# A change to a kernel

A Trainium2 kernel in Tile for eight cores. Each change is traced through the code before it is run; then its result is given, and at the end why.

## The inputs

From the reference program:

~~~python
D_MODEL = 1024
BATCH = 1
SEQ = 2048
DEPTH = 1
D_MIX = D_MODEL
N_GROUPS = 4
GROUP = D_MIX // N_GROUPS
HEAD_DIM = 64
LRU_BLOCKS = GROUP // HEAD_DIM
LRU_BLOCK_DIM = GROUP // LRU_BLOCKS
LRU_CONV = 4
LRU_C = 8.0
SC_CONV = 3
FOX_HEADS = GROUP // HEAD_DIM
NSA_HEADS = GROUP // HEAD_DIM
CMP_LEN = 32
CMP_STRIDE = 16
CMP_HIDDEN = 128
SLC_BLOCK = 64
SLC_TOPK = 16
WINDOW = 512
Q_BLOCK = 128
REL_BUCKETS = 32
REL_MAX_DIST = 128
D_FF = ((8 * D_MODEL // 3 + 255) // 256) * 256
NEG_INF = -1e30
BIG = 1e30
RMS_EPS = 1e-6
C_LRU_X = 0
C_LRU_G = C_LRU_X + GROUP
C_SC_B = C_LRU_G + GROUP
C_SC_C = C_SC_B + GROUP
C_SC_X = C_SC_C + GROUP
C_FOX_Q = C_SC_X + GROUP
C_FOX_K = C_FOX_Q + GROUP
C_FOX_V = C_FOX_K + GROUP
C_FOX_F = C_FOX_V + GROUP
C_NSA_Q = C_FOX_F + FOX_HEADS
C_NSA_KV = C_NSA_Q + GROUP
C_NSA_G = C_NSA_KV + 6 * HEAD_DIM
N_IN = C_NSA_G + 3 * NSA_HEADS
kernel_name = "hymba_style_hybrid_lru_conv_fox_nsa"
~~~

The reference program's inputs, by name, type and shape, before any split over the cores:

~~~text
x: bfloat16 [1, 2048, 1024]
norm_mix: bfloat16 [1, 1024]
w_in: bfloat16 [1, 1024, 2704]
lru_conv_w: bfloat16 [1, 4, 256]
lru_conv_b: bfloat16 [1, 256]
lru_w_gates: bfloat16 [1, 2, 4, 64, 64]
lru_b_gates: bfloat16 [1, 2, 256]
lru_lambda: bfloat16 [1, 256]
sc_conv_w: bfloat16 [1, 3, 256]
fox_f_bias: bfloat16 [1, 4]
fox_qk_norm: bfloat16 [1, 2, 64]
nsa_qk_norm: bfloat16 [1, 4, 64]
nsa_cmp_pos: bfloat16 [1, 2, 32, 64]
nsa_cmp_w1: bfloat16 [1, 2, 32, 64, 128]
nsa_cmp_w2: bfloat16 [1, 2, 128, 64]
nsa_gate_bias: bfloat16 [1, 12]
rel_bias: bfloat16 [32, 4]
out_norm: bfloat16 [1, 4, 256]
w_out: bfloat16 [1, 1024, 1024]
norm_ffn: bfloat16 [1, 1024]
w_gate_up: bfloat16 [1, 1024, 5632]
w_down: bfloat16 [1, 2816, 1024]
~~~

## The kernel

This version passes the check below. Parts that the changes do not touch are left out, as marked.

~~~python
import math
import numpy as np
import ml_dtypes
import concourse.bass as bass
from concourse import mybir
F32 = mybir.dt.float32
F16 = mybir.dt.float16
BF16 = mybir.dt.bfloat16
AF = mybir.ActivationFunctionType
OP = mybir.AluOpType
AX = mybir.AxisListType
DBG = None
SEQ, DM, NIN, DFF = 2048, 1024, 2704, 2816
EPS = 1e-6
MASK = -30000.0
NEG = -1e30
T_COMP, T_CMP, T_LRU, T_SC, T_P1 = 6, 9, 4, 12, 2
ONE2 = float(np.array([0x3C003C00], np.uint32).view(np.float32)[0])
def input_shard_spec():
    return {}
def _bucket(d):
    d = np.maximum(d, 0)
    f = (np.log(np.maximum(d, 1).astype(np.float32) / np.float32(16)) / np.float32(math.log(8.0))
         * np.float32(16)).astype(np.int32)
    return np.where(d < 16, d, np.minimum(16 + f, 31))
def _consts():
# ... lines 27 to 76 left out
    E = np.zeros((32, 8, 16, 16), np.float16)
# ... lines 78 to 90 left out
        for hp in range(2):
# ... lines 92 to 98 left out
    return dict(qc=qc, one=one, c32=c32, cm16=cm16, near=near.astype(bf), oh2=oh2.reshape(33, 144).astype(bf), sh=sh,
                E=E.reshape(32, 2048), f32s=f32s, bfs=bfs, id16=np.eye(128, dtype=np.float16),
                gsel=gsel.reshape(12, 768).astype(np.float16))
def kernel(tc, ins, outs):
    nc = tc.nc
    V, S, G, T, Y = nc.vector, nc.scalar, nc.gpsimd, nc.tensor, nc.sync
    C = _consts()
    H = {}
# ... lines 107 to 112 left out
    GRP = [list(range(8))]
    def dump(name, ap, shape=None, dt=None):
        if DBG is None:
            return
        d = nc.dram_tensor("dbg_" + name, list(ap.shape), ap.dtype)
        DBG[name] = "dbg_" + name
        Y.dma_start(out=d[:], in_=ap)
    def ins_of(r):
        return getattr(r, "ins", None) or getattr(r, "instruction", None) or r
    def act(o, i, f, **kw):
        return S.activation(o, i, f, **kw)
    with tc.sbuf_pool(name="pp", bufs=1) as P, tc.sbuf_pool(name="wr", bufs=5) as W8, \
            tc.sbuf_pool(name="wk", bufs=2) as K, tc.sbuf_pool(name="ov", bufs=1) as OV, \
            tc.psum_pool(name="ps", bufs=1) as PS:
        def ov(off, shape, dt, name):
            return OV.tile(shape, dt, name=name, offset=off)
        def k1(shape, dt=F32, name="w1k"):
            return K.tile(shape, dt, name=name, tag="w1k", bufs=5)
        def sc(dt=F32, n=512):
            return PS.tile([128, n], dt, name="sc", tag="sc", bufs=5)
        def zt(dt=F32, n=512):
            return PS.tile([128, n], dt, name="po", tag="po", bufs=2)
        def mt(dt=F32, n=512):
            return PS.tile([128, n], dt, name="mt", tag="mt", bufs=1)
        S.preload_act_table_set("natural_log_exp_and_others")
        xt = P.tile([128, 2, 1024], BF16, name="xt")
        xh = P.tile([48, 1024], BF16, name="xh", tag="xhp")
# ... lines 140 to 145 left out
        c32 = P.tile([128, 144], F32, name="c32")
        Y.dma_start(out=c32[:], in_=H["c32"][bass.ds(pid, 1), :, :].rearrange("o p f -> (o p) f"))
        prow = P.tile([8, 128], BF16, name="prow")
        S.dma_start(out=prow[0:8, :], in_=ins["norm_mix"][0].rearrange("(k p) -> k p", p=128))
        id16 = P.tile([128, 128], F16, name="id16")
        S.dma_start(out=id16[:], in_=H["id16"])
        bfs = P.tile([128, 416], BF16, name="bfs")
        S.dma_start(out=bfs[:], in_=H["bfs"])
        bones, onesb, ovl, idb = bfs[:, 0:128], bfs[:, 128:256], bfs[:, 256:288], bfs[:, 288:416]
        prw2 = P.tile([6, 128], BF16, name="prw2")
        for hh in range(2):
# ... lines 157 to 160 left out
        def w8(eng, loads, shape):
            t = W8.tile([128, 4096], BF16, name="w8")
            n = int(np.prod(shape))
            v = t[:, :n].rearrange("p (a b) -> p a b", a=shape[0])
            for dst, src in loads(v):
                eng.dma_start(out=dst, in_=src)
            return v
        def halves(v, lst, nh=2):
            r = []
            for (a, b, src) in lst:
                kk = src.shape[1]
                for hh in range(nh):
                    sl = slice(hh * kk // nh, (hh + 1) * kk // nh)
                    r.append((v[:, sl, a:b], src[:, sl, :]))
            return r
# ... lines 176 to 183 left out
        cm16 = P.tile([128, 80], F16, name="cm16")
# ... lines 185 to 187 left out
        posr = P.tile([32, 2, 64], BF16, name="posr")
        G.dma_start(out=posr[:], in_=ins["nsa_cmp_pos"][0].rearrange("s l d -> l s d"))
        fb = P.tile([1, 4], BF16, name="fb")
        G.dma_start(out=fb[:], in_=ins["fox_f_bias"][0:1, :])
        prw3 = P.tile([38, 128], BF16, name="prw3")
        def rows(r0, n, src):
            G.dma_start(out=prw3[r0:r0 + n, :], in_=src)
# ... lines 195 to 201 left out
        rel2 = P.tile([33, 4], BF16, name="rel2")
        V.memset(rel2[32:33, :], MASK)
        G.dma_start(out=rel2[0:32, :], in_=ins["rel_bias"][:, :])
        oh2 = P.tile([33, 16, 9], BF16, name="oh2")
        G.dma_start(out=oh2[:].rearrange("p a b -> p (a b)"), in_=H["oh2"])
        w2t = P.tile([128, 2, 64], BF16, name="w2t")
        G.dma_start(out=w2t[:], in_=ins["nsa_cmp_w2"][0].rearrange("s m d -> m s d"))
        gb = P.tile([1, 12], BF16, name="gb")
        G.dma_start(out=gb[:], in_=ins["nsa_gate_bias"][0:1, :])
        lwg = P.tile([128, 2, 2, 128], BF16, name="lwg")
# ... lines 212 to 216 left out
        gsel = P.tile([12, 768], F16, name="gsel")
        Y.dma_start(out=gsel[:], in_=H["gsel"])
        f32s = P.tile([128, 256], F32, name="f32s")
        Y.dma_start(out=f32s[:], in_=H["f32s"])
        tri, onesf = f32s[:, 0:128], f32s[:, 128:256]
        Kf = P.tile([128, 4, 8, 256], F16, name="Kf", tag="kf")
        Ks = P.tile([128, 8, 256], F16, name="Ks", tag="ks")
        Kw = P.tile([128, 8, 256], F16, name="Kw", tag="kw")
        Qf = P.tile([128, 4, 256], F16, name="Qf")
        Qs = P.tile([128, 4, 256], F16, name="Qs")
        Qw = P.tile([128, 4, 256], F16, name="Qw")
        UL = P.tile([128, 8, 64], F32, name="UL")
        CL = P.tile([128, 8, 64], F32, name="CL")
        LO = 29440
        Va = ov(0, [128, 16, 6, 128], F16, "Va")
        G.memset(Va[:, :, :, 64:128].bitcast(F32).rearrange("p a b c -> p (a b) c"), ONE2)
        epsc = P.tile([128, 1], F32, name="epsc")
        V.memset(epsc[:], EPS)
        for hh in range(2):
            V.memset(Kf[64:128, 2 * hh:2 * hh + 2].rearrange("p a b c -> p (a b c)").bitcast(F32), 0.0)
        onec = P.tile([128, 1], F32, name="onec")
        V.memset(onec[:], 1.0)
        xnT = ov(24576, [128, 8, 304], F16, "xnT")
        rr = P.tile([128, 4], F32, name="rr")
        junk = K.tile([128, 1024], BF16, name="junk", tag="ptw", bufs=2)
        ss = P.tile([128, 4], F32, name="ss")
        xs = ov(29440, [128, 3, 1024], F16, "xs")
        jv = K.tile([128, 1024], BF16, name="junkv", tag="ptw", bufs=2)
# ... lines 245 to 252 left out
        g1 = P.tile([128, 8], F32, name="g1")
# ... lines 254 to 270 left out
        V.tensor_tensor(xnT[:, :, 256:304], pt[:, 0:384].rearrange("p (k x) -> p k x", k=8),
                        g1[:].unsqueeze(2).to_broadcast([128, 8, 48]), OP.mult)
        def zmm(ps, wv, c0, n=256, cw=128):
            for k in range(8):
                mm = T.matmul(ps, lhsT=wv[:, k, c0:c0 + cw], rhs=xnT[:, k, 0:n], start=(k == 0), stop=(k == 7))
            return mm
        lo, hi = slice(0, 64), slice(64, 128)
        def qknorm(ps, nt, gain, outs_, perm=False):
            pv = ps[:].rearrange("p (t x) -> p t x", t=2)[:, 0:nt, :]
            sq = K.tile([128, 2, 256], BF16, name="sq")
# ... lines 281 to 283 left out
            ri = K.tile([128, 2, 256], F32, name="ri")
# ... lines 285 to 296 left out
        gq = P.tile([128, 4], F32, name="gq")
# ... lines 298 to 302 left out
        kcn = P.tile([64, 1], F32, name="kcn")
        V.tensor_copy(kcn[:], pp_[0:64, 3:4])
        kfs = ov(LO + 6144, [64, 4, 256], F16, "kfs")
        ksw = P.tile([64, 2, 256], F16, name="ksw")
        vtk = P.tile([128, 2, 392], F16, name="vtk")
        kvx = P.tile([128, 16, 18], F16, name="kvx")
        for m in range(2):
# ... lines 310 to 323 left out
            fl = K.tile([128, 2, 4], F32, name="fl")
# ... lines 325 to 329 left out
        ps = sc()
        for hh, c0 in ((0, 132), (1, 260)):
# ... lines 332 to 335 left out
        ps = sc()
# ... lines 337 to 340 left out
        ps = sc()
# ... lines 342 to 357 left out
        ET = mybir.EngineType
        man = tc.manual_schedule(engines={ET.PE, ET.Activation, ET.DVE, ET.SP})
        man.__enter__()
        NBW = P.tile([128, 4, 80], F16, name="NBW")
# ... lines 362 to 367 left out
        for (t_, r0) in ((Qw, 64), (Kw, 64), (Qf, 64), (Qs, 96), (Ks, 96)):
            v_ = t_[r0:128]
            v_ = v_.rearrange("p a b c -> p (a b c)") if len(v_.shape) == 4 else v_.rearrange("p a b -> p (a b)")
            G.memset(v_.bitcast(F32), 0.0)
        Y.dma_start(out=Ks[64:96].rearrange("p a b -> p (a b)"), in_=H["E"])
# ... lines 373 to 376 left out
        for hp in range(2):
            V.tensor_copy(Qw[0:64, 2 * hp:2 * hp + 2].rearrange("p a b -> p (a b)"),
                          Qs[0:64, 2 * hp:2 * hp + 2].rearrange("p a b -> p (a b)"))
        with tc.issue_after(trig):
            wD = w8(G, lambda v: halves(v, [(0, 512, win[:, :, 0:512])]), (8, 512))
            w1t = W8.tile([128, 4096], BF16, name="w8")[:].rearrange("p (l m) -> p l m", m=128)
# ... lines 383 to 389 left out
        def flat(t):
            return t.rearrange("p a b -> p (a b)")
        def ready(name, lag=1):
            return name in mark and clock[0] >= mark[name] + lag
        def until(name, lag=1):
            while not ready(name, lag):
                yield
        def at(t_):
            while clock[0] < t_:
                yield
        def setm(name):
            mark[name] = clock[0]
        def sig_steps(v):
            V.tensor_scalar(v, v, 1e30, 1.0, OP.min, OP.add)
            yield
            act(v, v, AF.Ln)
            act(v, v, AF.Exp, scale=-1.0)
            yield
        def gelu_steps(dst, xv_, n, off):
            w = ov(off, [128, n], F32, "ge%d" % off)
            act(w[:], xv_, AF.Square)
            yield
            V.scalar_tensor_tensor(w[:], w[:], 1.0 / 0.044715, xv_, OP.add, OP.mult)
            yield
            act(w[:], w[:], AF.Exp, scale=-2.0 * math.sqrt(2.0 / math.pi) * 0.044715)
            yield
            yield from sig_steps(w[:])
            V.tensor_mul(dst, xv_, w[:])
        mixed = P.tile([128, 8, 256], F16, name="mixed")
        def group_norm(g, y):
            sq = k1([128, 2, 256], BF16)
            act(flat(sq[:]), flat(y), AF.Square)
            yield
            st = sc()
            for t in range(2):
                T.matmul(st[:, 0:256], lhsT=onesb, rhs=sq[:, t, :], start=(t == 0), stop=(t == 1))
            yield
            ri = k1([128, 256])
            act(ri[:], st[:, 0:256], AF.Ln, scale=1.0 / 256, bias=epsc[:])
            act(ri[:], ri[:], AF.Exp, scale=-0.5)
            yield
            for t in range(2):
                V.scalar_tensor_tensor(mixed[:, 2 * g + t, :], y[:, t, :], og[:, 2 * g + t:2 * g + t + 1], ri[:],
                                       OP.mult, OP.mult)
        pf = P.tile([128, 40], F32, name="pf")
        g2, og, lcb = pf[:, 0:8], pf[:, 8:16], pf[:, 16:18]
        lcw, scw = pf[:, 24:32], pf[:, 32:38]
        nbg = P.tile([128, 4], F32, name="nbg")
        kap = P.tile([128, 4, 2], F32, name="kap")
# ... lines 439 to 441 left out
        def params():
# ... lines 443 to 457 left out
            act(kap[:, 0, :], kap[:, 0, :], AF.Exp, scale=-1.0)
            act(kap[:, 0, :], kap[:, 0, :], AF.Ln, bias=onec[:])
            yield
            V.tensor_scalar(kap[:, 1, :], lam, -1.0, 0.0, OP.mult, OP.max)
            V.tensor_add(kap[:, 0, :], kap[:, 0, :], kap[:, 1, :])
            V.tensor_scalar(kap[:, 1, :], kap[:, 0, :], -8.0, None, OP.mult)
            setm("pf")
            yield
        def fox_q():
# ... lines 467 to 472 left out
            sq = K.tile([128, 2, 256], BF16, name="sq")
# ... lines 474 to 476 left out
            ri = K.tile([128, 2, 256], F32, name="ri")
            act(flat(ri[:]), st[:], AF.Ln, scale=1.0 / 64, bias=epsc[:])
            act(flat(ri[:]), flat(ri[:]), AF.Exp, scale=-0.5)
            yield
# ... lines 481 to 485 left out
        fac = [P.tile([128, 2, 256], F16, name="gf%d" % b) for b in range(3)]
        def gates():
            gts = P.tile([12, 256], F16, name="gts")
            gtf = P.tile([12, 256], F32, name="gtf")
            ps = sc()
            for hh in range(2):
                T.matmul(ps[0:12, 128 * hh:128 * hh + 128], lhsT=gb[:], rhs=onesb[0:1, :], start=(hh == 0), stop=False)
            for k in range(8):
                T.matmul(ps[0:12, 0:256], lhsT=wB[:, k, 388:400], rhs=xnT[:, k, 0:256], start=False, stop=(k == 7))
            yield
            act(gtf[:], ps[0:12, 0:256], AF.Exp, scale=-1.0)
            yield
            V.tensor_scalar(gtf[:], gtf[:], 1e30, 1.0, OP.min, OP.add)
            yield
            act(gtf[:], gtf[:], AF.Ln)
            act(gts[:], gtf[:], AF.Exp, scale=-1.0)
            yield
            for b in (2, 0, 1):
# ... lines 504 to 507 left out
                yield
                S.copy(flat(fac[b][:]), pg[:])
            setm("gates")
            yield
        zer = P.tile([128, 128], F16, name="zer")
        V.memset(zer[:], 0.0)
        def values():
            lg = P.tile([128, 16, 4], F32, name="lg")
            for v0, v1 in ((4, 6), (0, 4)):
                for m in range(2):
                    if v0 == 0:
                        V.tensor_copy(lg[:, 8 * m:8 * m + 8, :], VLs[m][:, :, 384:392].bitcast(F32))
                    (S.copy if v0 == 0 and m == 0 else V.tensor_copy)(
                                  Va[:, 8 * m:8 * m + 8, v0:v1, 0:64],
                                  VLs[m][:, :, 64 * v0:64 * v1].rearrange("p j (v d) -> p j v d", d=64))
                    if v0 == 0:
                        yield
                if v0:
                    setm("Va")
                    yield
            pl = sc()
            T.matmul(pl[:, 0:64], lhsT=tri, rhs=lg[:].rearrange("p j h -> p (j h)"), start=True, stop=True)
            T.matmul(pl[:, 64:128], lhsT=onesf, rhs=lg[:].rearrange("p j h -> p (j h)"), start=True, stop=True)
            cs3 = P.tile([128, 4, 64], F32, name="cs3")
            zz, tot, inc, cw = cs3[:, 0, :], cs3[:, 1, :], cs3[:, 2, :], cs3[:, 3, :]
            V.memset(zz, 1.0)
            V.memset(zz.rearrange("p (h j) -> p h j", j=16)[:, :, 0:1], 0.0)
            yield
            V.tensor_copy(tot.rearrange("p (h j) -> p j h", j=16), pl[:, 64:128].rearrange("p (j h) -> p j h", h=4))
            V.tensor_tensor_scan(inc, zz, tot, 0.0, OP.mult, OP.add)
            V.tensor_sub(inc, inc, tot)
            V.tensor_tensor(cw.rearrange("p (j h) -> p j h", h=4), pl[:, 0:64].rearrange("p (j h) -> p j h", h=4),
                            inc.rearrange("p (h j) -> p j h", j=16), OP.add)
            V.tensor_scalar(cw, cw, 1.0 / 64, None, OP.mult)
            yield
            c3 = P.tile([128, 16, 4, 3], F16, name="c3")
            cwv = cw.rearrange("p (j h) -> p j h", h=4)
            V.tensor_copy(c3[:, :, :, 0], cwv)
            V.tensor_tensor(cwv, cwv, c3[:, :, :, 0], OP.subtract)
            V.tensor_copy(c3[:, :, :, 1], cwv)
            V.tensor_tensor(cwv, cwv, c3[:, :, :, 1], OP.subtract)
            V.tensor_copy(c3[:, :, :, 2], cwv)
            yield
            cT = ov(50176, [12, 8, 16, 16], F16, "cT")
            for jh in range(2):
                pcc = sc(F16, 1024)
                for j in range(8):
                    T.transpose(pcc[0:12, 128 * j:128 * j + 128], c3[:, 8 * jh + j].rearrange("p h t -> p (h t)"), id16[:])
                (V.tensor_copy if jh == 0 else S.copy)(
                    cT[:, :, :, 8 * jh:8 * jh + 8].rearrange("p r i j -> p j r i"),
                    pcc[0:12, :].rearrange("p (j r i) -> p j r i", r=8, i=16))
                yield
            for h in range(4):
                Y.dma_start(out=Kf[65:68, h, :, :], in_=cT[3 * h:3 * h + 3].rearrange("p r i j -> p r (i j)"))
            setm("crow")
        ULs = P.tile([128, 64], F32, name="ULs")
        hb = P.tile([128, 2], F32, name="hb")
        BT = P.tile([128, 4, 16, 16], F16, name="BT")
        late = {}
        yb = ov(LO + 8192, [128, 2, 256], F32, "yb")
        def kv_in():
            ps = sc()
            zmm(ps[:, 0:256], wB, 4)
            yield
            S.copy(kvx[:, :, 0:16].rearrange("p l j -> p j l"), ps[:, 0:256].rearrange("p (j l) -> p j l", l=16))
            setm("kvx")
            yield
        def comp():
            for s in range(2):
# ... lines 577 to 585 left out
                V.tensor_copy(hb[:, s:s + 1], pu[:, 16:17])
                V.tensor_tensor(hb[:, s:s + 1], hb[:, s:s + 1], pu[:, 35:36], OP.add)
            with tc.collective(replica_groups=GRP, shared_outs=[UL[:], Ks[0:64]], sems=2) as cc:
                s0, s4 = cc.sems
# ... lines 590 to 593 left out
            hold = P.tile([1, 8], F32, name="hold")
# ... lines 595 to 599 left out
        def bias_cmp():
# ... lines 601 to 604 left out
            tsb = P.tile([9, 4, 16], F16, name="tsb")
            V.tensor_copy(tsb[:].rearrange("p h i -> p i h"), pn[0:9, 0:64].rearrange("p (i h) -> p i h", h=4))
            yield
            for jh in range(2):
                pb = sc()
                for j in range(8):
                    T.matmul(pb[:, 64 * j:64 * j + 64], lhsT=sh[:, 8 * jh + j, :], rhs=tsb[:].rearrange("p h i -> p (h i)"),
                             start=True, stop=True)
                yield
                S.copy(
                    BT[:, :, 8 * jh:8 * jh + 8, :].rearrange("p h j i -> p j h i"),
                    pb[:].rearrange("p (j h i) -> p j h i", h=4, i=16))
            setm("BT")
            yield
        yd = P.tile([128, 2, 256], F32, name="yd")
        yc = P.tile([128, 2, 256], F32, name="yc")
        def fin_act(po, clamp=False):
            rs = K.tile([64, 512], F32, name="rs", bufs=2)
            if clamp:
                V.tensor_scalar(rs[:], po[64:128, :], 1e-30, None, OP.max)
                act(rs[:], rs[:], AF.Ln)
            else:
                act(rs[:], po[64:128, :], AF.Ln)
            act(rs[:], rs[:], AF.Exp, scale=-1.0)
            return rs
        def fin_dve(po, rs, kind, hp):
            if kind == "f":
                for hh in range(2):
                    V.tensor_tensor(yc[64 * hh:64 * hh + 64, hp, :], po[0:64, 256 * hh:256 * hh + 256],
                                    rs[:, 256 * hh:256 * hh + 256], OP.mult)
                return
            tmp = k1([128, 256])
            for hh in range(2):
                V.tensor_tensor(tmp[64 * hh:64 * hh + 64], po[0:64, 256 * hh:256 * hh + 256],
                                rs[:, 256 * hh:256 * hh + 256], OP.mult)
            f_ = fac[dict(c=0, s=1, w=2)[kind]]
            if kind == "w":
                G.tensor_tensor(yd[:, hp, :], tmp[:], f_[:, hp, :], OP.mult)
            else:
                tm2 = k1([128, 256])
                G.tensor_tensor(tm2[:], tmp[:], f_[:, hp, :], OP.mult)
                G.tensor_tensor(yd[:, hp, :], yd[:, hp, :], tm2[:], OP.add)
        def cmp_steps():
            kcT = P.tile([64, 128], F16, name="kcT")
            vca = P.tile([128, 128], BF16, name="vca")
            V.memset(vca[:, 64:128], 1.0)
            hd = K.tile([128, 2, 16, 8], F32, name="hd", bufs=1)
            V.memset(hd[:, :, 15:16, 7:8], 0.0)
            for s in range(2):
                u_ = UL[:, :, 32 * s:32 * s + 16].rearrange("p r j -> p j r")
                l_ = UL[:, :, 32 * s + 16:32 * s + 32].rearrange("p r j -> p j r")
                V.scalar_tensor_tensor(hd[:, s, :, 0:7], u_[:, :, 0:7], hb[:, s:s + 1], l_[:, :, 1:8], OP.add, OP.add)
                V.scalar_tensor_tensor(hd[:, s, 0:15, 7:8], u_[:, 0:15, 7:8], hb[:, s:s + 1], l_[:, 1:16, 0:1], OP.add, OP.add)
            yield
            hg = K.tile([128, 256], F16, name="hg", bufs=1)
# ... lines 660 to 665 left out
            sq = K.tile([64, 128], BF16, name="sqc", bufs=1)
            act(sq[:], pk[0:64, 0:128], AF.Square)
            kct = K.tile([64, 128], F32, name="kct", bufs=1)
# ... lines 669 to 674 left out
            ric = K.tile([64, 128], F32, name="ric", bufs=1)
            act(ric[:], p2_[0:64, 0:128], AF.Ln, scale=1.0 / 64, bias=epsc[0:64])
            act(ric[:], ric[:], AF.Exp, scale=-0.5)
            yield
# ... lines 679 to 682 left out
            pcT = P.tile([128, 4, 256], BF16, name="pcT", tag="xhp")
            pc = ov(54272, [128, 8, 128], BF16, "pc")
            nm = K.tile([128, 8], F32, name="nm", bufs=1)
            sm = K.tile([128, 8], F32, name="sm", bufs=1)
            for m in range(2):
# ... lines 688 to 694 left out
                yield
                V.tensor_reduce(nm[:, 4 * m:4 * m + 4], ps[:].rearrange("p (h n) -> p h n", h=4), AX.X, OP.max, negate=True)
                V.tensor_scalar(nm[:, 4 * m:4 * m + 4], nm[:, 4 * m:4 * m + 4], 20000.0, None, OP.min)
                yield
# ... lines 699 to 717 left out
            im = K.tile([128, 3, 64], F32, name="im", bufs=1)
            im8 = K.tile([128, 8, 32], F32, name="im8", bufs=1)
# ... lines 720 to 726 left out
            m8 = K.tile([128, 2, 2, 8], F32, name="m8", bufs=1)
# ... lines 728 to 732 left out
            sn = K.tile([128, 64], F16, name="sn", bufs=1)
# ... lines 734 to 743 left out
            for hp in range(2):
                po = sc()
                for hh in range(2):
                    T.matmul(po[:, 256 * hh:256 * hh + 256], lhsT=vca[:], rhs=pcT[:, 2 * hp + hh, :], start=(hh == 0),
                             stop=(hh == 1))
                yield
                rs = fin_act(po, True)
                yield
                fin_dve(po, rs, "c", hp)
                yield
        xr = P.tile([128, 2, 16, 19], F16, name="xr")
        ga = ov(LO, [128, 2, 256], F32, "ga")
        ya = ov(LO + 2048, [128, 2, 256], F32, "ya")
        hl = ov(LO + 4096, [128, 2, 256], F32, "hl")
        Ac = ov(LO + 6144, [128, 2, 256], F32, "Ac")
        th = ov(LO + 8192, [128, 2, 2, 256], F32, "th")
        aa = ov(LO + 12288, [128, 2, 2, 256], F32, "aa")
        xc = P.tile([128, 2, 256], F16, name="xc")
        def lru1():
            for t in range(2):
                ps = sc()
                zmm(ps[:, 0:304], wD, 128 * t, n=304)
                yield
                S.copy(xr[:, t, :, 3:19], ps[:, 0:256].rearrange("p (j i) -> p j i", i=16))
                V.tensor_copy(xr[:, t, :, 0:3], ps[:, 256:304].rearrange("p (j i) -> p j i", i=3))
                yield
# ... lines 770 to 772 left out
                yield
                act(xc[:, t, :], pc[:, 0:256], AF.Identity, bias=lcb[:, t:t + 1])
                yield
                pg = sc()
# ... lines 777 to 779 left out
                for g in range(2):
                    act(th[:, g, t, :], pg[:, 256 * g:256 * g + 256], AF.Exp, scale=-1.0, bias=nbg[:, 2 * g + t:2 * g + t + 1])
            yield
            yield from sig_steps(th[:].rearrange("p a b c -> p (a b c)"))
            for t in range(2):
                V.tensor_scalar(aa[:, 1, t, :], th[:, 0, t, :], kap[:, 1, t:t + 1], None, OP.mult)
            yield
            A0, A1 = flat(aa[:, 0]), flat(aa[:, 1])
            T0, T1 = flat(th[:, 0]), flat(th[:, 1])
            G.tensor_mul(T1, T1, flat(xc[:]))
            act(A0, A1, AF.Exp)
            act(A1, A1, AF.Tanh, scale=-1.0)
            S.preload_act_table_set("natural_log_exp_and_others")
            yield
            V.tensor_mul(T0, A0, A0)
            V.scalar_tensor_tensor(A1, T0, 1.0, A1, OP.add, OP.mult)
            V.tensor_scalar(A1, A1, 1e-30, None, OP.max)
            yield
            act(A1, A1, AF.Ln)
            act(A1, A1, AF.Exp, scale=0.5)
            yield
            V.tensor_mul(A1, A1, T1)
            V.memset(T0, 0.0)
            V.tensor_copy(T0.rearrange("p (r i) -> p r i", i=16)[:, :, 0:1], A0.rearrange("p (r i) -> p r i", i=16)[:, :, 0:1])
            V.memset(A0.rearrange("p (r i) -> p r i", i=16)[:, :, 0:1], 0.0)
            yield
            V.tensor_tensor_scan(flat(Ac[:]), A0, T0, 0.0, OP.mult, OP.add)
            yield
            V.tensor_tensor_scan(flat(hl[:]), A0, A1, 0.0, OP.mult, OP.add)
            yield
            CLs = P.tile([128, 64], F32, name="CLs")
            for t in range(2):
                V.tensor_copy(CLs[:, 32 * t:32 * t + 16], Ac[:, t, :].rearrange("p (j i) -> p j i", i=16)[:, :, 15])
                V.tensor_copy(CLs[:, 32 * t + 16:32 * t + 32], hl[:, t, :].rearrange("p (j i) -> p j i", i=16)[:, :, 15])
            late["CLs"] = CLs
            setm("lru1")
            yield
        def carry():
            yield from until("comp", 0)
            with tc.collective(replica_groups=GRP, shared_outs=[CL[:]], sems=1) as cc:
                (s0,) = cc.sems
                n0 = cc.remote_dma_broadcast_einops(CL[:], late["CLs"][:], remote_sem=s0, repeat="R p f -> S p R f")
                cc.wait_inc(s0, n0, acquire=[CL[:]])
            setm("CL")
        def lru_gate():
            ps = sc()
            zmm(ps[:, 0:256], wD, 256)
            yield
            zmm(ps[:, 256:512], wD, 384)
            yield
            act(flat(ga[:]), ps[:], AF.Copy)
            yield
            yield from gelu_steps(flat(ga[:]), flat(ga[:]), 512, 57472)
            yield
        def short_conv():
            for t in range(2):
# ... lines 836 to 838 left out
                cs = K.tile([128, 304], F32, name="cs", bufs=1)
                act(cs[:], ps[:, 0:304], AF.Copy)
                ps = sc()
                zmm(ps[:, 0:304], wF, 128 * t, n=304)
                yield
                u = K.tile([128, 16, 19], F16, name="u", bufs=1)
                V.tensor_mul(u[:, :, 3:19], cs[:, 0:256].rearrange("p (j i) -> p j i", i=16),
                             ps[:, 0:256].rearrange("p (j i) -> p j i", i=16))
                V.tensor_mul(u[:, :, 0:3], cs[:, 256:304].rearrange("p (j i) -> p j i", i=3),
                             ps[:, 256:304].rearrange("p (j i) -> p j i", i=3))
                yield
                pc = sc()
                for k in range(3):
                    T.matmul(pc[:, 0:256], lhsT=dsc[:, t, k, :], rhs=u[:, :, k + 1:k + 17], start=(k == 0), stop=(k == 2))
                yield
                cs2 = k1([128, 256])
                act(cs2[:], pc[:, 0:256], AF.Copy)
                ps = sc()
                zmm(ps[:, 0:256], wE, 128 * t)
                yield
                V.tensor_mul(yb[:, t, :], cs2[:], ps[:, 0:256])
            yield
            yield from group_norm(1, yb[:])
            dump("yb", yb[:])
            yield
        def lru_finish():
            yield from until("CL", 3)
            for t in range(2):
                ah = K.tile([128, 2, 129], F32, name="ah", bufs=1)
                clv = CL[:].rearrange("p r (a j) -> p a j r", j=16)
                V.tensor_copy(ah[:, 0, 0:128].rearrange("p (j r) -> p j r", r=8), clv[:, 2 * t, :, :])
                V.tensor_copy(ah[:, 1, 0:128].rearrange("p (j r) -> p j r", r=8), clv[:, 2 * t + 1, :, :])
                hp = K.tile([128, 136], F32, name="hp", bufs=1)
                V.memset(hp[:, 0:1], 0.0)
                V.tensor_tensor_scan(hp[:, 1:129], ah[:, 0, 0:128], ah[:, 1, 0:128], 0.0, OP.mult, OP.add)
                yield
                hs = K.tile([128, 16, 8], F32, name="hs", bufs=1)
                V.tensor_tensor(hs[:], hp[:, 0:128].rearrange("p (j r) -> p j r", r=8),
                                c32[:, 1:9].unsqueeze(1).to_broadcast([128, 16, 8]), OP.mult)
                hin = K.tile([128, 16], F32, name="hin", bufs=1)
                V.tensor_reduce(hin[:], hs[:], AX.X, OP.add)
                yield
                tmp = k1([128, 256])
                V.tensor_tensor(tmp[:].rearrange("p (j i) -> p j i", i=16), Ac[:, t, :].rearrange("p (j i) -> p j i", i=16),
                                hin[:].unsqueeze(2).to_broadcast([128, 16, 16]), OP.mult)
                V.tensor_add(tmp[:], tmp[:], hl[:, t, :])
                V.tensor_mul(ya[:, t, :], tmp[:], ga[:, t, :])
                yield
            yield from group_norm(0, ya[:])
            dump("ya", ya[:])
            yield
        Kf4 = Kf[:].rearrange("p h r (i j) -> p h j (r i)", j=16)
        Ks4 = Ks[:].rearrange("p r (i j) -> p j (r i)", j=16)
        Kw4 = Kw[:].rearrange("p r (i j) -> p j (r i)", j=16)
        Qk = dict(f=Qf, s=Qs, w=Qw)
        TILES = dict(w=((0, 1, 2), (3, 4, 5), (6, 7, 8), (9, 10, 11), (12, 13, 14, 15)),
                     f=((0,), (1,), (2,), (3,), (4,), (5,), (6,), (7, 13, 14, 15), (8, 9), (10, 11, 12)))
        TILES["s"] = TILES["f"]
        MR = dict(f=64, s=96, w=64)
        units = [(kd, hp) for kd in ("w", "f", "s") for hp in range(2)]
        def layout(kind, blocks):
            o, r = 0, []
            for j in blocks:
                W = min(80, 256 - 16 * j) if kind == "w" else 256 - 16 * j
                r.append((j, o, W))
                o += 2 * W
            return r, o
        def scores(kind, hp, blocks, ps):
            lay, tot = layout(kind, blocks)
            hs = slice(2 * hp, 2 * hp + 2)
            mm = []
            if kind == "w" and blocks[0] < 12:
                mm.append((ps[:, 0:480].rearrange("p (b x) -> p b x", b=3), id16[:],
                           NBW[:, hs, :].rearrange("p h x -> p (h x)").unsqueeze(1).to_broadcast([128, 3, 160])))
            for (j, o, W) in lay:
                v = ps[:, o:o + 2 * W].rearrange("p (h x) -> p h x", h=2)
                if kind == "f":
                    for hh in range(2):
                        mm.append((v[:, hh, :], Kf4[:, 2 * hp + hh, j, :], Qf[:, 2 * hp + hh, 16 * j:256]))
                else:
                    mm.append((v, (Ks4 if kind == "s" else Kw4)[:, j, :], Qk[kind][:, hs, 16 * j:16 * j + W]))
            for (j, o, W) in lay:
                v = ps[:, o:o + 2 * W].rearrange("p (h x) -> p h x", h=2)
                if kind == "f":
                    mm.append((v[:, :, 0:16], id16[:], cm16[:, 48:64].unsqueeze(1).to_broadcast([128, 2, 16])))
                elif kind == "s" or blocks[0] >= 12:
                    w2 = min(W, 32)
                    mm.append((v[:, :, 0:w2], id16[:], NBW[:, hs, 0:w2]))
            for x_, (o_, l_, r_) in enumerate(mm):
                T.matmul(o_, lhsT=l_, rhs=r_, start=(x_ == 0), stop=(x_ == len(mm) - 1))
            return lay, tot
        NEG2 = float(np.array([0xFB53FB53], np.uint32).view(np.float32)[0])
        later = []
        def defer(d, fn):
            later.append((clock[0] + d, fn))
        def p1_stream():
            for ui, (kind, hp) in enumerate(units):
                need = dict(w=[], f=["Qf", "crow"], s=["sel"])[kind]
                for n_ in need:
                    yield from until(n_, 3 if n_ == "crow" else 1)
                M = K.tile([128, 2, 256], F16, name="M", bufs=3)
                if kind == "w":
                    G.memset(M[:].rearrange("p a b -> p (a b)").bitcast(F32), NEG2)
                for blocks in TILES[kind]:
                    ps = sc()
                    lay, tot = scores(kind, hp, blocks, ps)
                    for (j, o, W) in lay:
                        v = ps[:, o:o + 2 * W].rearrange("p (h x) -> p h x", h=2)
                        mv = M[:, :, 16 * j:16 * j + W]
                        if j == 0 and kind != "w":
                            V.tensor_copy(flat(M[:]), ps[:])
                        else:
                            V.tensor_tensor(mv, v, mv, OP.max)
                    yield
                defer(0, lambda M=M, ui=ui: max_a(M, ui))
        def max_a(M, ui):
            kind, hp = units[ui]
# ... lines 956 to 958 left out
            nm = K.tile([128, 4], F16, name="nm2", bufs=3)
            def b():
                V.tensor_reduce(nm[:], pt[:, 0:512].rearrange("p (e k) -> p e k", e=4), AX.X, OP.max, negate=True)
                defer(1, c)
            def c():
                for e in range(4):
                    T.transpose(pt[0:1, 512 + 128 * e:640 + 128 * e], nm[:, e:e + 1], id16[:])
                defer(1, d)
            def d():
                S.copy(Qk[kind][MR[kind]:MR[kind] + 1, 2 * hp:2 * hp + 2, :].rearrange("p a b -> p (a b)"),
                       pt[0:1, 512:1024])
                setm("max%d" % ui)
            defer(1, b)
        def p2_stream():
            for ui, (kind, hp) in enumerate(units):
                yield from until("max%d" % ui)
                yield from until("Va")
                po = PS.tile([128, 512], F32, name="po", tag="po", bufs=2)
                pov = po[:].rearrange("p (h x) -> p h x", h=2)
                tl = TILES[kind]
                for bi, blocks in enumerate(tl):
                    ps = sc()
                    lay, tot = scores(kind, hp, blocks, ps)
                    pt = K.tile([128, 512], F16, name="pt2", bufs=4)
                    act(pt[:, 0:tot], ps[:, 0:tot], AF.Exp)
                    defer(2, lambda *a, lay=lay, pt=pt, bi=bi, po=po, pov=pov, kind=kind, hp=hp, ui=ui, n=len(tl):
                          pv(lay, pt, bi, po, pov, kind, hp, ui, n))
                    yield
        def pv(lay, pt, bi, po, pov, kind, hp, ui, n):
            first = bi == 0
            if kind == "w" and first:
                T.matmul(po[:], lhsT=zer[:], rhs=Va[:, 0:4, 5, :], start=True, stop=False)
                first = False
            for x_, (j, o, W) in enumerate(lay):
                last = bi == n - 1 and x_ == len(lay) - 1
                r_ = pt[:, o:o + 2 * W].rearrange("p (h x) -> p h x", h=2)
                if kind == "f":
                    for hh in range(2):
                        T.matmul(pov[:, hh, 16 * j:256], lhsT=Va[:, j, 2 * hp + hh, :], rhs=r_[:, hh, :],
                                 start=(first and hh == 0), stop=(last and hh == 1))
                else:
                    T.matmul(pov[:, :, 16 * j:16 * j + W], lhsT=Va[:, j, 4 if kind == "s" else 5, :], rhs=r_,
                             start=first, stop=last)
                first = False
            if bi == n - 1:
                def fa():
                    rs = fin_act(po)
                    defer(1, lambda: fd(rs))
                def fd(rs):
                    fin_dve(po, rs, kind, hp)
                    setm("fin_%s%d" % (kind, hp))
                defer(1, fa)
        def chain(*gs):
            for g_ in gs:
                yield from g_()
        def w_until(name, lag):
            return lambda: until(name, lag)
        def w_at(t_):
            return lambda: at(t_)
        def comp_done():
            setm("comp")
            yield
        def until_pf():
            yield from until("pf")
        def gnc():
            yield from until("fin_f1")
            yield from group_norm(2, yc[:])
            dump("yc", yc[:])
        lanes = [chain(fox_q, values),
                 chain(gates, bias_cmp),
                 chain(kv_in, params, w_at(T_COMP), comp, comp_done, w_at(T_CMP), cmp_steps),
                 chain(w_at(T_LRU), until_pf, lru1, lru_gate, carry, w_at(T_SC), short_conv, lru_finish, gnc)]
        p1, p2 = p1_stream(), p2_stream()
        def step(g_):
            if g_ is None:
                return None
            try:
                next(g_)
                return g_
            except StopIteration:
                return None
        while p1 is not None or p2 is not None or later or any(l_ is not None for l_ in lanes):
            due = [f_ for (t_, f_) in later if t_ <= clock[0]]
            later[:] = [q_ for q_ in later if q_[0] > clock[0]]
            for f_ in due:
                f_()
            p1 = step(p1) if clock[0] >= T_P1 else p1
            p2 = step(p2)
            lanes = [step(l_) for l_ in lanes]
            clock[0] += 1
        for _ in group_norm(3, yd[:]):
            pass
        man.__exit__(None, None, None)
        dump("yd", yd[:])
        dump("mixed", mixed[:])
        wo = late["wo"]
# ... lines 1055 to 1058 left out
        wds = ins["w_down"][0].rearrange("(f p) n -> p f n", p=128)
        wd = [w8(Y, lambda v, nh=nh, d=d: halves(v, [(0, 512, wds[:, 8 * d:min(22, 8 * d + 8), 512 * nh:512 * nh + 512])]),
                 (min(22, 8 * d + 8) - 8 * d, 512)) for nh in range(2) for d in range(3)]
        junk = K.tile([128, 1024], BF16, name="junk2", tag="ptw", bufs=2)
        x1 = ov(16384, [128, 2, 1024], F32, "x1")
        xs = ov(29440, [128, 3, 1024], F16, "xs2")
        s2 = P.tile([128, 2], F32, name="s2")
        xn2 = P.tile([128, 8, 256], F16, name="xn2", tag="ks")
        for m in range(2):
            for nh in range(2):
                ps = sc()
                for k in range(8):
                    T.matmul(ps[:], lhsT=mixed[:, k, 128 * m:128 * m + 128], rhs=wo[nh][:, k, :], start=(k == 0),
                             stop=(k == 7))
                V.tensor_tensor(x1[:, m, 512 * nh:512 * nh + 512], ps[:], xt[:, m, 512 * nh:512 * nh + 512], OP.add)
            act(junk[:], x1[:, m, :], AF.Square, accum_out=s2[:, m:m + 1])
        act(s2[:], s2[:], AF.Ln, scale=1.0 / DM, bias=epsc[:])
        act(s2[:], s2[:], AF.Exp, scale=-0.5)
        for m in range(2):
# ... lines 1078 to 1101 left out
        fin = P.tile([128, 2, 1024], BF16, name="fin", tag="kw")
        og_ = [P.tile([128, 8, 2, 512], BF16, name="og0", tag="kf"), ov(0, [128, 8, 2, 512], BF16, "og1")]
# ... lines 1104 to 1120 left out
~~~

## The check

Each version is built for the chip and then run in the instruction-level simulator with its race detector on. The run must end, and the outputs must be finite and agree with the reference within bounds. A version can fail by a data race, a semaphore race, a deadlock, NaN or inf, wrong values, a read of memory that it has not written, or a refusal by the build. The simulator fills memory that was never written with NaN and refuses most reads of bytes that still belong to an earlier tile. Tile gives a tile its slot at its first write; tiles of one tag take their slots in the order in which the code first writes them, while other ready work may be reordered; a deadlock over slots is found when the kernel is built.

## Change 1, to the kernel above

~~~diff
--- before.py
+++ after.py
@@ -400,7 +400,7 @@
         def setm(name):
             mark[name] = clock[0]
         def sig_steps(v):
-            V.tensor_scalar(v, v, 1e30, 1.0, OP.min, OP.add)
+            G.tensor_scalar(v, v, 1e30, 1.0, OP.min, OP.add)
             yield
             act(v, v, AF.Ln)
             act(v, v, AF.Exp, scale=-1.0)
@@ -414,7 +414,8 @@
             act(w[:], w[:], AF.Exp, scale=-2.0 * math.sqrt(2.0 / math.pi) * 0.044715)
             yield
             yield from sig_steps(w[:])
-            V.tensor_mul(dst, xv_, w[:])
+            G.tensor_mul(dst, xv_, w[:])
+            yield
         mixed = P.tile([128, 8, 256], F16, name="mixed")
         def group_norm(g, y):
             sq = k1([128, 2, 256], BF16)
@@ -530,30 +531,30 @@
             T.matmul(pl[:, 64:128], lhsT=onesf, rhs=lg[:].rearrange("p j h -> p (j h)"), start=True, stop=True)
             cs3 = P.tile([128, 4, 64], F32, name="cs3")
             zz, tot, inc, cw = cs3[:, 0, :], cs3[:, 1, :], cs3[:, 2, :], cs3[:, 3, :]
-            V.memset(zz, 1.0)
-            V.memset(zz.rearrange("p (h j) -> p h j", j=16)[:, :, 0:1], 0.0)
-            yield
-            V.tensor_copy(tot.rearrange("p (h j) -> p j h", j=16), pl[:, 64:128].rearrange("p (j h) -> p j h", h=4))
+            G.memset(zz, 1.0)
+            G.memset(zz.rearrange("p (h j) -> p h j", j=16)[:, :, 0:1], 0.0)
+            yield
+            S.copy(tot.rearrange("p (h j) -> p j h", j=16), pl[:, 64:128].rearrange("p (j h) -> p j h", h=4))
             V.tensor_tensor_scan(inc, zz, tot, 0.0, OP.mult, OP.add)
-            V.tensor_sub(inc, inc, tot)
-            V.tensor_tensor(cw.rearrange("p (j h) -> p j h", h=4), pl[:, 0:64].rearrange("p (j h) -> p j h", h=4),
+            G.tensor_sub(inc, inc, tot)
+            G.tensor_tensor(cw.rearrange("p (j h) -> p j h", h=4), pl[:, 0:64].rearrange("p (j h) -> p j h", h=4),
                             inc.rearrange("p (h j) -> p j h", j=16), OP.add)
-            V.tensor_scalar(cw, cw, 1.0 / 64, None, OP.mult)
+            G.tensor_scalar(cw, cw, 1.0 / 64, None, OP.mult)
             yield
             c3 = P.tile([128, 16, 4, 3], F16, name="c3")
             cwv = cw.rearrange("p (j h) -> p j h", h=4)
-            V.tensor_copy(c3[:, :, :, 0], cwv)
-            V.tensor_tensor(cwv, cwv, c3[:, :, :, 0], OP.subtract)
-            V.tensor_copy(c3[:, :, :, 1], cwv)
-            V.tensor_tensor(cwv, cwv, c3[:, :, :, 1], OP.subtract)
-            V.tensor_copy(c3[:, :, :, 2], cwv)
+            G.tensor_copy(c3[:, :, :, 0], cwv)
+            G.tensor_tensor(cwv, cwv, c3[:, :, :, 0], OP.subtract)
+            G.tensor_copy(c3[:, :, :, 1], cwv)
+            G.tensor_tensor(cwv, cwv, c3[:, :, :, 1], OP.subtract)
+            G.tensor_copy(c3[:, :, :, 2], cwv)
             yield
             cT = ov(50176, [12, 8, 16, 16], F16, "cT")
             for jh in range(2):
                 pcc = sc(F16, 1024)
                 for j in range(8):
                     T.transpose(pcc[0:12, 128 * j:128 * j + 128], c3[:, 8 * jh + j].rearrange("p h t -> p (h t)"), id16[:])
-                (V.tensor_copy if jh == 0 else S.copy)(
+                S.copy(
                     cT[:, :, :, 8 * jh:8 * jh + 8].rearrange("p r i j -> p j r i"),
                     pcc[0:12, :].rearrange("p (j r i) -> p j r i", r=8, i=16))
                 yield
@@ -618,11 +619,12 @@
             yield
         yd = P.tile([128, 2, 256], F32, name="yd")
         yc = P.tile([128, 2, 256], F32, name="yc")
+        tiny = P.tile([128, 1], F32, name="tiny")
+        V.memset(tiny[:], 1e-30)
         def fin_act(po, clamp=False):
             rs = K.tile([64, 512], F32, name="rs", bufs=2)
             if clamp:
-                V.tensor_scalar(rs[:], po[64:128, :], 1e-30, None, OP.max)
-                act(rs[:], rs[:], AF.Ln)
+                act(rs[:], po[64:128, :], AF.Ln, bias=tiny[64:128])
             else:
                 act(rs[:], po[64:128, :], AF.Ln)
             act(rs[:], rs[:], AF.Exp, scale=-1.0)
@@ -630,12 +632,12 @@
         def fin_dve(po, rs, kind, hp):
             if kind == "f":
                 for hh in range(2):
-                    V.tensor_tensor(yc[64 * hh:64 * hh + 64, hp, :], po[0:64, 256 * hh:256 * hh + 256],
+                    G.tensor_tensor(yc[64 * hh:64 * hh + 64, hp, :], po[0:64, 256 * hh:256 * hh + 256],
                                     rs[:, 256 * hh:256 * hh + 256], OP.mult)
                 return
             tmp = k1([128, 256])
             for hh in range(2):
-                V.tensor_tensor(tmp[64 * hh:64 * hh + 64], po[0:64, 256 * hh:256 * hh + 256],
+                G.tensor_tensor(tmp[64 * hh:64 * hh + 64], po[0:64, 256 * hh:256 * hh + 256],
                                 rs[:, 256 * hh:256 * hh + 256], OP.mult)
             f_ = fac[dict(c=0, s=1, w=2)[kind]]
             if kind == "w":
@@ -791,17 +793,18 @@
             act(A1, A1, AF.Tanh, scale=-1.0)
             S.preload_act_table_set("natural_log_exp_and_others")
             yield
-            V.tensor_mul(T0, A0, A0)
+            G.tensor_mul(T0, A0, A0)
+            yield
             V.scalar_tensor_tensor(A1, T0, 1.0, A1, OP.add, OP.mult)
-            V.tensor_scalar(A1, A1, 1e-30, None, OP.max)
-            yield
-            act(A1, A1, AF.Ln)
+            yield
+            act(A1, A1, AF.Ln, bias=tiny[:])
             act(A1, A1, AF.Exp, scale=0.5)
             yield
-            V.tensor_mul(A1, A1, T1)
-            V.memset(T0, 0.0)
-            V.tensor_copy(T0.rearrange("p (r i) -> p r i", i=16)[:, :, 0:1], A0.rearrange("p (r i) -> p r i", i=16)[:, :, 0:1])
-            V.memset(A0.rearrange("p (r i) -> p r i", i=16)[:, :, 0:1], 0.0)
+            G.tensor_mul(A1, A1, T1)
+            G.memset(T0, 0.0)
+            G.tensor_copy(T0.rearrange("p (r i) -> p r i", i=16)[:, :, 0:1], A0.rearrange("p (r i) -> p r i", i=16)[:, :, 0:1])
+            G.memset(A0.rearrange("p (r i) -> p r i", i=16)[:, :, 0:1], 0.0)
+            yield
             yield
             V.tensor_tensor_scan(flat(Ac[:]), A0, T0, 0.0, OP.mult, OP.add)
             yield
@@ -842,9 +845,9 @@
                 zmm(ps[:, 0:304], wF, 128 * t, n=304)
                 yield
                 u = K.tile([128, 16, 19], F16, name="u", bufs=1)
-                V.tensor_mul(u[:, :, 3:19], cs[:, 0:256].rearrange("p (j i) -> p j i", i=16),
+                G.tensor_mul(u[:, :, 3:19], cs[:, 0:256].rearrange("p (j i) -> p j i", i=16),
                              ps[:, 0:256].rearrange("p (j i) -> p j i", i=16))
-                V.tensor_mul(u[:, :, 0:3], cs[:, 256:304].rearrange("p (j i) -> p j i", i=3),
+                G.tensor_mul(u[:, :, 0:3], cs[:, 256:304].rearrange("p (j i) -> p j i", i=3),
                              ps[:, 256:304].rearrange("p (j i) -> p j i", i=3))
                 yield
                 pc = sc()
@@ -856,7 +859,7 @@
                 ps = sc()
                 zmm(ps[:, 0:256], wE, 128 * t)
                 yield
-                V.tensor_mul(yb[:, t, :], cs2[:], ps[:, 0:256])
+                G.tensor_mul(yb[:, t, :], cs2[:], ps[:, 0:256])
             yield
             yield from group_norm(1, yb[:])
             dump("yb", yb[:])
@@ -866,23 +869,25 @@
             for t in range(2):
                 ah = K.tile([128, 2, 129], F32, name="ah", bufs=1)
                 clv = CL[:].rearrange("p r (a j) -> p a j r", j=16)
-                V.tensor_copy(ah[:, 0, 0:128].rearrange("p (j r) -> p j r", r=8), clv[:, 2 * t, :, :])
-                V.tensor_copy(ah[:, 1, 0:128].rearrange("p (j r) -> p j r", r=8), clv[:, 2 * t + 1, :, :])
+                G.tensor_copy(ah[:, 0, 0:128].rearrange("p (j r) -> p j r", r=8), clv[:, 2 * t, :, :])
+                G.tensor_copy(ah[:, 1, 0:128].rearrange("p (j r) -> p j r", r=8), clv[:, 2 * t + 1, :, :])
                 hp = K.tile([128, 136], F32, name="hp", bufs=1)
-                V.memset(hp[:, 0:1], 0.0)
+                G.memset(hp[:, 0:1], 0.0)
+                yield
                 V.tensor_tensor_scan(hp[:, 1:129], ah[:, 0, 0:128], ah[:, 1, 0:128], 0.0, OP.mult, OP.add)
                 yield
                 hs = K.tile([128, 16, 8], F32, name="hs", bufs=1)
-                V.tensor_tensor(hs[:], hp[:, 0:128].rearrange("p (j r) -> p j r", r=8),
+                G.tensor_tensor(hs[:], hp[:, 0:128].rearrange("p (j r) -> p j r", r=8),
                                 c32[:, 1:9].unsqueeze(1).to_broadcast([128, 16, 8]), OP.mult)
+                yield
                 hin = K.tile([128, 16], F32, name="hin", bufs=1)
                 V.tensor_reduce(hin[:], hs[:], AX.X, OP.add)
                 yield
                 tmp = k1([128, 256])
-                V.tensor_tensor(tmp[:].rearrange("p (j i) -> p j i", i=16), Ac[:, t, :].rearrange("p (j i) -> p j i", i=16),
+                G.tensor_tensor(tmp[:].rearrange("p (j i) -> p j i", i=16), Ac[:, t, :].rearrange("p (j i) -> p j i", i=16),
                                 hin[:].unsqueeze(2).to_broadcast([128, 16, 16]), OP.mult)
-                V.tensor_add(tmp[:], tmp[:], hl[:, t, :])
-                V.tensor_mul(ya[:, t, :], tmp[:], ga[:, t, :])
+                G.tensor_add(tmp[:], tmp[:], hl[:, t, :])
+                G.tensor_mul(ya[:, t, :], tmp[:], ga[:, t, :])
                 yield
             yield from group_norm(0, ya[:])
             dump("ya", ya[:])
@@ -929,6 +934,7 @@
             return lay, tot
         NEG2 = float(np.array([0xFB53FB53], np.uint32).view(np.float32)[0])
         later = []
+        ends = []
         def defer(d, fn):
             later.append((clock[0] + d, fn))
         def p1_stream():
@@ -963,12 +969,12 @@
             def c():
                 for e in range(4):
                     T.transpose(pt[0:1, 512 + 128 * e:640 + 128 * e], nm[:, e:e + 1], id16[:])
-                defer(1, d)
+                ends.append(d)
             def d():
                 S.copy(Qk[kind][MR[kind]:MR[kind] + 1, 2 * hp:2 * hp + 2, :].rearrange("p a b -> p (a b)"),
                        pt[0:1, 512:1024])
                 setm("max%d" % ui)
-            defer(1, b)
+            ends.append(b)
         def p2_stream():
             for ui, (kind, hp) in enumerate(units):
                 yield from until("max%d" % ui)
@@ -1045,6 +1051,9 @@
             p1 = step(p1) if clock[0] >= T_P1 else p1
             p2 = step(p2)
             lanes = [step(l_) for l_ in lanes]
+            for f_ in ends:
+                f_()
+            ends.clear()
             clock[0] += 1
         for _ in group_norm(3, yd[:]):
             pass
~~~

### Trace

1. The hunks, in order.
- `sig_steps`: the min/add on `v` moves from `V` to `G`.
- `gelu_steps`: the last product moves to `G`, and a `yield` follows it.
- `values`: the `zz` memsets, the subtract into `inc`, the add and scale into `cw`, and the `c3` splitting move to `G`. The copy of `pl[:, 64:128]` into `tot` and the first `cT` copy move to `S`.
- New tile `tiny` [128, 1] F32 in pool `pp`, set to 1e-30; `fin_act` uses it as a bias in place of the max.
- `fin_dve`: the products of `po` and `rs` move to `G`.
- `lru1`: five operations on T0, A0, A1 move to `G`; a max becomes the bias `tiny[:]`; yields are added.
- `short_conv`: two products into `u` and one into `yb` move to `G`.
- `lru_finish`: the `ah` copies, the `hp` memset and four elementwise operations move to `G`; yields are added.
- `ends`: a new list run at the end of each tick; `b` and `d` of `max_a` go there.

2. `sig_steps`: may the operand be on `G`? In `lru1` it is `th`, an `ov` tile, hence SBUF. In `gelu_steps` it is `w`, also an `ov` tile. Following `act(v, v, AF.Ln)` is a cross-engine read that Tile tracks by tile access. Both operands are SBUF, so the move is legal here.

3. `gelu_steps`: `G.tensor_mul(dst, xv_, w[:])`. From `lru_gate`, `dst` and `xv_` are both `flat(ga[:])`, SBUF. Its other possible caller lies in the left-out part of `cmp_steps`; where its `xv_` lives is not shown and is not used here. The extra `yield` only adds a tick to the lane.

4. `values`, the memsets and copies. `zz` is a slice of `cs3`, an SBUF tile of `P`. Memset to 1.0, then zero at j = 0, in that order on `G`; each Q7 core works on its own 16 partitions in both, so no other core's bytes are touched. `S.copy(tot..., pl[:, 64:128]...)` reads PSUM on the scalar engine, which may read it. The scan stays on `V` and reads `zz`, `tot`. These lines hold.

5. `values`, the add into `cw`. The question is where its inputs live. The line reads
`G.tensor_tensor(cw.rearrange(...), pl[:, 0:64].rearrange("p (j h) -> p j h", h=4), inc..., OP.add)`.
`pl = sc()`, and `sc` returns `PS.tile([128, n], dt, name="sc", tag="sc", bufs=5)`, where `PS` is `tc.psum_pool(name="ps", bufs=1)`. So `pl[:, 0:64]` is 64 F32 columns of a PSUM bank, written by the `tri` matmul. `G` is bound by `V, S, G, T, Y = nc.vector, nc.scalar, nc.gpsimd, nc.tensor, nc.sync`. The instruction is therefore a GpSimd add with a PSUM input. The Trainium skill's PSUM page states that GpSimd has neither read nor write access to PSUM, and that any such operation fails the back end's verifier. The line has no copy to SBUF before it: `S` moves only columns 64 to 127 into `tot`. This is a refusal, on every schedule, since the engine is named explicitly and no `nc.any` routing can alter it.

6. The rest of `values`. `G.tensor_scalar(cw, ...)` and the `c3` operations use `cs3` and `c3`, both from `P`. Reads of `c3[:, :, :, 0]` after its write are per partition, hence on the same core. `S.copy` into `cT` reads the F16 `pcc` from PSUM into SBUF; legal. Nothing more here.

7. `tiny` and `fin_act`. `V.memset(tiny[:], 1e-30)` stands in the body of `kernel` before any generator is stepped, so it is traced before the first reader. `act(rs[:], po[64:128, :], AF.Ln, bias=tiny[64:128])` gives a [64, 1] bias on the same partitions as its input. For x = 0 the result is Ln(1e-30), as the max gave; for a softmax sum near 1, adding 1e-30 vanishes in F32. Values stay the same within rounding.

8. `fin_dve`. For kind "f": `G.tensor_tensor(yc[...], po[0:64, 256 * hh:256 * hh + 256], rs[...], OP.mult)`. `po` comes from `PS.tile([128, 512], F32, name="po", tag="po", bufs=2)` in `p2_stream`; for kind "c" it is `sc()`. Both are PSUM. With hh = 0 and 1 the columns are 0:256 and 256:512. The same holds for the `tmp` products of kinds "w", "s" and "c". All are the fault of step 5 again. Only the later `G.tensor_tensor(yd..., tmp[:], f_...)` lines, unchanged, have pure SBUF operands.

9. `lru1`. T0 and T1 are `th`, A0 and A1 are `aa`, all SBUF. T0 = A0*A0 on `G`, then `V` forms (T0 + 1)*A1, then `Ln` with bias 1e-30. The tanh argument is -A1; the sign of `kap` is in printed lines -8 times a softplus form, so A1 is not positive and tanh is not negative. After the memset of T0, the first column of each run is copied from A0 before A0's own column is zeroed, in queue order and on the same partitions. The scan then reads A0 and T0. No fault shows.

10. `short_conv`. `G.tensor_mul(u[:, :, 3:19], cs[...], ps[:, 0:256]...)` follows `ps = sc()` and `zmm(ps[:, 0:304], wF, ...)`, so `ps` is PSUM; so is `ps[:, 256:304]` in the next product, and `ps[:, 0:256]` after the `wE` matmuls in `G.tensor_mul(yb[:, t, :], cs2[:], ps[:, 0:256])`. For t = 0 and 1 that makes six more illegal instructions.

11. `lru_finish`. `CL`, `ah`, `hp`, `hs`, `c32`, `hin`, `Ac`, `hl`, `ga` and `ya` are all from `P`, `K` or `OV`. The scan reads `ah` columns 0:128, all written, and writes `hp` 1:129; the product reads `hp` 0:128, with column 0 memset. Sound.

12. `ends`. Does the list change while it is iterated? `b` calls `defer(1, c)`, which appends to `later`; `d` calls `setm`. Neither appends to `ends`. `max_a` at tick t puts `b` in; it runs at the end of t; `c` is due at t + 1 and puts `d` in, run at the end of t + 1. `mark["max..."]` is still set, so `p2_stream` proceeds and the loop ends with `ends` empty.

13. Weighing. Synchronisation, the tick changes and the new bias close on the printed lines. The GpSimd instructions with PSUM inputs in `values`, `fin_dve` and `short_conv` do not, and they are certain whatever the order. The forecast is that the build refuses the kernel for a GpSimd operand in PSUM, before any simulated step.

Verdict before the run: the build refuses it (chance of passing: 3 in 100).

### Result

The version was refused by the build.

~~~text
ValueError: I-836 (InstTensorTensor): ins[0], tensor 'sc_779', is in PSUM, which the Pool engine (nc.gpsimd) cannot read or write, and the compiler refuses it. Issue this instruction on nc.vector or nc.scalar, or give it a tensor in SBUF
~~~

## Trying a fix

Steps 5, 8 and 10 found this. I-836 reports `ins[0]`, `sc_779`: likely step 5's `pl`, because step 10's `u` products have their PSUM tile second. A repair must give every listed PSUM product an engine that reaches PSUM; `nc.vector` does without extra tiles.

~~~diff
--- before.py
+++ after.py
@@ -538,5 +538,5 @@
             V.tensor_tensor_scan(inc, zz, tot, 0.0, OP.mult, OP.add)
             G.tensor_sub(inc, inc, tot)
-            G.tensor_tensor(cw.rearrange("p (j h) -> p j h", h=4), pl[:, 0:64].rearrange("p (j h) -> p j h", h=4),
+            V.tensor_tensor(cw.rearrange("p (j h) -> p j h", h=4), pl[:, 0:64].rearrange("p (j h) -> p j h", h=4),
                             inc.rearrange("p (h j) -> p j h", j=16), OP.add)
             G.tensor_scalar(cw, cw, 1.0 / 64, None, OP.mult)
@@ -633,10 +633,10 @@
             if kind == "f":
                 for hh in range(2):
-                    G.tensor_tensor(yc[64 * hh:64 * hh + 64, hp, :], po[0:64, 256 * hh:256 * hh + 256],
+                    V.tensor_tensor(yc[64 * hh:64 * hh + 64, hp, :], po[0:64, 256 * hh:256 * hh + 256],
                                     rs[:, 256 * hh:256 * hh + 256], OP.mult)
                 return
             tmp = k1([128, 256])
             for hh in range(2):
-                G.tensor_tensor(tmp[64 * hh:64 * hh + 64], po[0:64, 256 * hh:256 * hh + 256],
+                V.tensor_tensor(tmp[64 * hh:64 * hh + 64], po[0:64, 256 * hh:256 * hh + 256],
                                 rs[:, 256 * hh:256 * hh + 256], OP.mult)
             f_ = fac[dict(c=0, s=1, w=2)[kind]]
@@ -846,7 +846,7 @@
                 yield
                 u = K.tile([128, 16, 19], F16, name="u", bufs=1)
-                G.tensor_mul(u[:, :, 3:19], cs[:, 0:256].rearrange("p (j i) -> p j i", i=16),
+                V.tensor_mul(u[:, :, 3:19], cs[:, 0:256].rearrange("p (j i) -> p j i", i=16),
                              ps[:, 0:256].rearrange("p (j i) -> p j i", i=16))
-                G.tensor_mul(u[:, :, 0:3], cs[:, 256:304].rearrange("p (j i) -> p j i", i=3),
+                V.tensor_mul(u[:, :, 0:3], cs[:, 256:304].rearrange("p (j i) -> p j i", i=3),
                              ps[:, 256:304].rearrange("p (j i) -> p j i", i=3))
                 yield
@@ -860,5 +860,5 @@
                 zmm(ps[:, 0:256], wE, 128 * t)
                 yield
-                G.tensor_mul(yb[:, t, :], cs2[:], ps[:, 0:256])
+                V.tensor_mul(yb[:, t, :], cs2[:], ps[:, 0:256])
             yield
             yield from group_norm(1, yb[:])
~~~

Six lines return to `V`, each with one PSUM input, which VectorE may read; the other moved lines have SBUF operands wherever the printed code shows them. Tile orders the new crossings between `V` and `G`. Remaining risks are a PSUM `xv_` in the left-out `gelu_steps` call of `cmp_steps`, though `hd` is the likely operand, the space for `tiny`, and a slot deadlock from the shifted ticks that the refusal hid. A pass is likely. Chance of passing: 77 in 100.

The patched version deadlocked.

~~~text
concourse.bass_interp.DeadlockException: Deadlock detected!
Tile hp_1993 (needed by I-1994, InstMemset from kernel.py::875) is waiting for a slot of tag 'hp' (without tag= or offset=, a tile's tag is its name) of pool 'wk' (bufs=1); all of that tag's slots are held by hp_1906.
Tile th_519 (needed by I-884, InstActivation from kernel.py::123) is waiting for a slot of tag 'offset=37632 bytes=4096 bufs=1 align_bytes=32' of pool 'ov' (bufs=1); all of that tag's slots are held by sh_138.
Tile sc_927 (needed by I-928, InstMatmult from kernel.py::612) is waiting for a slot of tag 'sc' (without tag= or offset=, a tile's tag is its name) of pool 'ps' (bufs=5); all of that tag's slots are held by sc_840, sc_866, sc_886, sc_908, sc_916.
[cut]
~~~

### A second try, on top of the first

The GpSimd refusal is gone; the first try uncovered a deadlock that it hid. `I-884`, the first write of `th_519`, waits at offset 37632 for `sh_138`. The last reads of `sh` are `bias_cmp`'s matmuls, and `I-928` there waits for a slot for `sc_927`. All five slots are held. By their numbers, `sc_840` is likely `pg`, `sc_866` the first `pb`, `sc_886` the next `ps` of `lru1`, `sc_908` a `p2_stream` tile and `sc_916` the first `pcc`. Their consumers on `S` are `I-884` or stand behind it. The change moved that `pcc` copy from `V` to `S`, closing the ring. A repair must free one slot without `S`; returning this copy to `V` shifts no tick. The `hp_1993` line looks like a consequence; the message is cut.

~~~diff
--- before.py
+++ after.py
@@ -555,5 +555,5 @@
                 for j in range(8):
                     T.transpose(pcc[0:12, 128 * j:128 * j + 128], c3[:, 8 * jh + j].rearrange("p h t -> p (h t)"), id16[:])
-                S.copy(
+                (V.tensor_copy if jh == 0 else S.copy)(
                     cT[:, :, :, 8 * jh:8 * jh + 8].rearrange("p r i j -> p j r i"),
                     pcc[0:12, :].rearrange("p (j r i) -> p j r i", r=8, i=16))
~~~

With the copy on `V`, `sc_916` is released while `S` still waits, so `sc_927` takes the fifth slot, the last reads of `sh` run, and `th_519` gets its bytes. The count is exact, with four slots still held by `S`, and the reading of the numbers rests partly on left-out lines. The earlier `p2_stream` start and the added yields may hide another slot cycle in the cut part of the message, so a pass is only moderately likely. Chance of passing: 66 in 100.

The patched version passed the check.

The run confirms that build and simulation now pass together; the patched version was not run on a chip. The two patches together cure both faults: the last gives up one copy on `S`, and the refusal patch had given up six lines on `G`. The slot holders were partly guessed from left-out lines, and apart from that copy no run tests the hunks singly. "every listed PSUM product" is wrong for `cw`: that line is `OP.add`. The "must" there is too strict as well, since the message also allows a tensor in SBUF. "the other moved lines have SBUF operands" holds only for lines moved to `G`: the copies of `pl` and `pcc` moved to `S` read PSUM, which `S` may do. Nor must a repair of the deadlock free a slot without `S`: `lru1` could also wait for `BT` before writing `th`, which no run tried.

## Why change 1 failed

The rule comes from the message and from the Trainium skill's PSUM page: GpSimd cannot read or write PSUM. Before the change the same operations ran on `V`, which may read PSUM.

The deadlock has a second rule. Of overlapping tiles placed by offset, Tile keeps the first writes in program order, and a later tile's first write waits for the last use of the earlier one. Here the activation queue is scheduled by hand, so everything traced behind such a write on `S` waits as well. If that earlier tile's last use needs a slot of `sc` and all are held, some holder must be drained by instructions that do not wait behind that write. Before the change the first `pcc` copy on `V` could do that.

On a chip. The build refuses this version, so no program exists and nothing reaches a chip.

The trace in hindsight. The forecast of a refusal by the build was right. Step 5 decided it by following `pl` to `sc()` and the PSUM pool, and steps 8 and 10 extend it. The message names one instruction, so no run shows each line refused.

Step 8 is false in "Only the later `G.tensor_tensor(yd..., tmp[:], f_...)` lines": `G.tensor_tensor(tm2[:], tmp[:], f_[:, hp, :], OP.mult)` and the addition of `tm2` into `yd` are pure SBUF too.

Step 13 is false in "Synchronisation, the tick changes and the new bias close on the printed lines": once the refusal was mended, the run deadlocked. Step 6 called the `cT` copy on `S` legal, which it is, but its "Nothing more here" is false: it did not ask what `S` waits for before reaching it.

Step 3 leaves a left-out caller open, and step 9 takes the softplus form partly from left-out lines of `params`. The patched version keeps the `tiny`, `ends` and SBUF moves to `G`.

To carry over. When elementwise work is moved from the vector engine to GpSimd, follow every operand back to the pool that made it: an operand in PSUM, input or output, makes the move illegal. An input must first be copied to SBUF by an engine that can read PSUM, and an output must go to SBUF. When a copy that frees a slot moves to another queue, check what that queue may be waiting for ahead of it.
